# A change to a kernel

A Trainium2 kernel in raw Bass. Each change is traced through the code before it is run; then its result is given, and at the end why.

## The inputs

From the reference program:

~~~python
D_MODEL = 1024
BATCH = 1
SEQ = 1024
DEPTH = 2
DEC_BATCH = 1
DEC_SEQ = 64
PAST_LEN = 256
CHUNK = 64
MIX_W = D_MODEL
W_A = MIX_W // 2
W_B = MIX_W - W_A
HD_A = 64
N_HEADS_A = W_A // HD_A
N_KV_A = 2
N_IDX = 4
IDX_DIM = 64
MAX_TOPK = 256
HD_B = 128
N_HEADS_B = W_B // HD_B
Q_BLOCK = 128
ROPE_THETA = 10000.0
EPS = 1e-6
IDX_SCALE = (IDX_DIM ** -0.5) * (N_IDX ** -0.5)
IN_SIZES = (W_A, N_KV_A * HD_A, N_KV_A * HD_A, W_A,
            N_IDX * IDX_DIM, IDX_DIM, N_IDX,
            W_B, W_B, W_B, W_B)
IN_W = sum(IN_SIZES)
kernel_name = 'hymba_dsa_retention_stream_step'
_drawn_inputs = setup_inputs
def setup_inputs(seed: int = 0) -> dict:
    key = jax.random.key(seed)
    ks = jax.random.split(key, 16)
    f32 = jnp.float32
    D = D_MODEL
    return {
        'x_prompt': jax.random.normal(ks[0], (BATCH, SEQ, D), f32),
        'x_sample': jax.random.normal(ks[1], (DEC_BATCH, DEC_SEQ, D), f32),
        'cache_k_a': jax.random.normal(ks[2], (DEPTH, DEC_BATCH, PAST_LEN, N_KV_A, HD_A), f32),
        'cache_v_a': jax.random.normal(ks[3], (DEPTH, DEC_BATCH, PAST_LEN, N_KV_A, HD_A), f32),
        'cache_kidx_a': jax.random.normal(ks[4], (DEPTH, DEC_BATCH, PAST_LEN, IDX_DIM), f32),
        'state_s_b': 0.5 * jax.random.normal(ks[5], (DEPTH, DEC_BATCH, N_HEADS_B, HD_B, HD_B), f32),
        'c_prompt': jax.random.normal(ks[6], (BATCH, D), f32),
        'c_sample': jax.random.normal(ks[7], (DEC_BATCH, D), f32),
        'w_ada': 0.5 * (D ** -0.5) * jax.random.normal(ks[8], (DEPTH, D, 3 * D), f32),
        'b_ada': 0.02 * jax.random.normal(ks[9], (DEPTH, 3 * D), f32),
        'g_pre': 1.0 + 0.05 * jax.random.normal(ks[10], (DEPTH, D), f32),
        'w_in': (D ** -0.5) * jax.random.normal(ks[11], (DEPTH, D, IN_W), f32),
        'w_out': (MIX_W ** -0.5) * jax.random.normal(ks[12], (DEPTH, MIX_W, D), f32),
        'g_post': 1.0 + 0.05 * jax.random.normal(ks[13], (DEPTH, D), f32),
    }
def setup_inputs(seed=0):
    import zlib
    import numpy as np
    out = dict(_drawn_inputs(seed))
    spreads = {}
    factors = {}
    for name, (base, spread) in spreads.items():
        noise = np.random.default_rng([zlib.crc32(name.encode()), seed]).standard_normal(out[name].shape)
        drawn = base * np.exp(spread * noise) if base else spread * noise
        out[name] = __import__('jax').numpy.asarray(drawn.astype(out[name].dtype))
    for name, factor in factors.items():
        out[name] = (out[name] * factor).astype(out[name].dtype)
    return out
~~~

## The kernel

This version passes the check below. Parts that the changes do not touch are left out, as marked.

~~~python
from contextlib import ExitStack
import numpy as np
import concourse.bass as bass
from concourse import mybir
ALU = mybir.AluOpType
ACT = mybir.ActivationFunctionType
F32 = mybir.dt.float32
F32R = mybir.dt.float32r
BF16 = mybir.dt.bfloat16
I32 = mybir.dt.int32
P = 128
D = 1024
KT = D // P
DEPTH = 2
SEQ = 1024
DEC = 64
PAST = 256
PT_ = SEQ // P
NT = PT_ + 1
SAMPLE = PT_
# ... lines 21 to 38 left out
NCH = len(KIND)
STEPS = DEPTH * NCH * NT
RET0, GATE, ATT0, OUT0, OUT1 = 1, 5, 6, 8, 9
# ... lines 42 to 53 left out
def step_of(l, c, t):
    return (l * NCH + c) * NT + t
def lct(g):
    return g // (NCH * NT), g // NT % NCH, g % NT
# ... lines 58 to 86 left out
SCORE_COLS = score_offset(NT)
# ... lines 88 to 103 left out
    for g, last in ((i + 1, False), (i + 2, True)):
# ... lines 105 to 178 left out
    before = sum(n for k, n in ADA_QUOTA.items() if k < g)
# ... lines 180 to 199 left out
    turns, logits = ["vec"], []
# ... lines 201 to 235 left out
RAWS = 3
# ... lines 237 to 280 left out
    def wait_taken(self, eng, key):
        slot, turn = self.place(key)
        eng.wait_ge(self.taken[slot], turn + 1)
# ... lines 284 to 287 left out
class Stores:
    def __init__(self, sem):
        self.sem, self.issued = sem, 0
    def add(self, dma):
        dma.then_inc(self.sem, 16)
        self.issued += 16
# ... lines 294 to 296 left out
def build(nc, x_prompt, x_sample, cache_k_a, cache_v_a, cache_kidx_a, state_s_b, c_prompt, c_sample,
# ... lines 298 to 301 left out
    with ExitStack() as ctx:
        def sb(name, shape, dt=F32):
            return ctx.enter_context(nc.sbuf_tensor(name, shape, dt))
        def sem(name):
            return ctx.enter_context(nc.semaphore(name))
        ret_dram = nc.dram_tensor("ret_dram", (NT, P, 512), F32, kind="Internal").ap()
        att_dram = nc.dram_tensor("att_dram", (NT, P, 512), F32, kind="Internal").ap()
# ... lines 309 to 320 left out
        U = sb("U", [P, 6016])
# ... lines 322 to 330 left out
        pre_scale = sb("pre_scale", [P, DEPTH, KT, 2])
        pre_shift = sb("pre_shift", [P, DEPTH, KT, 2])
        post_gate = sb("post_gate", [P, DEPTH, KT, 2])
# ... lines 334 to 388 left out
        gate_rows = [U[:, 4096:5120], probsT_more[:, 1024:2048]]
        y1 = [U[:, 5120:5632], probs_last[:, 0:512]]
        y0 = score[:, 0:SCORE_COLS].rearrange("p (t n) -> p t n", t=NT)
# ... lines 392 to 405 left out
        proj = [bank("proj0"), bank("proj1")]
# ... lines 407 to 409 left out
        ada_banks = proj + logit_banks
# ... lines 411 to 440 left out
        proj_taken = sem("proj_taken")
# ... lines 442 to 456 left out
        pv_done = sem("pv_done")
        out_full = sem("out_full")
        out_taken = sem("out_taken")
        ret_out = sem("ret_out")
        gate_scaled = sem("gate_scaled")
# ... lines 462 to 467 stand in the diff
        input_rooted = sem("input_rooted")
        diagonal_ready = sem("diagonal_ready")
        masks_done = sem("masks_done")
        last_squared = sem("last_squared")
        dve_done = sem("dve_done")
# ... lines 473 to 482 left out
        turns = Ring(turn_banks, TURN_AT, turn_full, turn_taken)
# ... lines 484 to 496 left out
        def x_slot(n):
            return n % 3
        def x_before(n):
            return [m for m in range(n) if x_slot(m) == x_slot(n)]
        def xt(n):
            return third_input if n < NT and x_slot(n) == 2 else xt_slots[x_slot(n)]
# ... lines 503 to 508 left out
        def wait_x(eng, n):
            eng.wait_ge(x_landed[x_slot(n)], 16 * (len(x_before(n)) + 1))
# ... lines 511 to 543 left out
        def _(sp):
            def load_x(src_p, src_s, n, t):
                if t == SAMPLE:
                    sp.dma_start(xt(n)[0:DEC, :], src_s).then_inc(x_landed[x_slot(n)], 16)
                else:
                    sp.dma_start(xt(n), src_p).then_inc(x_landed[x_slot(n)], 16)
# ... lines 550 to 553 left out
            def load_raw(n):
# ... lines 555 to 557 left out
                dst = w_raw[:, n % RAWS, :]
                l, c, k = s // KT // NCH, s // KT % NCH, s % KT
                src = w_in[l, k * P:(k + 1) * P, :]
                if KIND[c] == "idx":
                    dma = sp.dma_start(dst[:, 0:324], src[:, Q_I:Q_B])
                elif KIND[c] == "ret":
                    part = src[:, Q_B:G_END].rearrange("p (s h n) -> p s h n", s=4, h=NHB)
                    dma = sp.dma_start(dst.rearrange("p (s n) -> p s n", s=4), part[:, :, c - RET0, :])
                elif KIND[c] == "gate":
                    dma = sp.dma_start(dst, src[:, G_A:Q_I])
                elif KIND[c] == "att":
                    n_ = c - ATT0
                    sp.dma_start(dst[:, 0:256], src[:, 256 * n_:256 * (n_ + 1)]).then_inc(raw_landed[n % RAWS], 16)
                    kv = src[:, K_A:G_A].rearrange("p (s h n) -> p s h n", s=2, h=NKV)
                    dma = sp.dma_start(dst[:, 256:384].rearrange("p (s n) -> p s n", s=2), kv[:, :, n_, :])
                else:
                    a = (c - OUT0) * 512
                    dma = sp.dma_start(dst, w_out[l, k * P:(k + 1) * P, a:a + 512])
# ... lines 576 to 598 left out
            for dst, src in ((cos_b, t_cos_b), (sin_b, t_sin_b), (causal, t_causal)):
                sp.dma_start(dst[:], src).then_inc(tables_landed, 16)
# ... lines 601 to 610 left out
            x_stores = [Stores(s) for s in x_stored]
            for i in range(-1, STEPS + 2):
                while raw < len(RAW) and i + 2 < STEPS and RAW[raw] in \
                        [("w", weight_slice(g)) for g in (i + 1, i + 2) if g < STEPS]:
# ... lines 615 to 622 left out
                if kind(i) in ("idx", "att"):
# ... lines 624 to 627 left out
                    if kind(i) == "idx":
                        dst = ki_prompt[l, 0, t * P:(t + 1) * P, :] if t < SAMPLE else ki_sample[l, 0]
                    else:
                        h = c - ATT0
                        dst = k_prompt[l, 0, t * P:(t + 1) * P, h, :] if t < SAMPLE else k_sample[l, 0, :, h, :]
                        blk = t if t < SAMPLE else SAMPLE_BLOCK
                        vdst = v_prompt[l, 0, t * P:(t + 1) * P, h, :] if t < SAMPLE else v_sample[l, 0, :, h, :]
                        value_stores.add(sp.dma_start(vdst, values[0:n, h, blk, :]))
                    key_stores[ROPE[i] % 2].add(sp.dma_start(dst, src[0:n, :]))
                if kind(i + 1) in ("idx", "att") and lct(i + 1)[2] == 2:
# ... lines 638 to 645 left out
                    if kind(i + 1) == "att":
                        sp.wait_ge(proj_taken, i + 2)
# ... lines 648 to 650 left out
                if kind(i + 1) == "ret" and lct(i + 1)[2] == 4:
                    l, c, _ = lct(i + 1)
                    if c > RET0:
                        sp.wait_ge(out_full, RET[i + 1] // NT * NT)
                        logits.wait_taken(sp, ("kv", step_of(l, c - 1, SAMPLE)))
# ... lines 656 to 659 left out
                if kind(j) == "ret" and lct(j)[2] in (SAMPLE - 1, SAMPLE):
                    l, c, t = lct(j)
                    logits.wait_taken(sp, ("kv", j))
                    dst = s_prompt if t < SAMPLE else s_sample
                    state_stores.add(sp.dma_start(dst[l, 0, c - RET0], state_out[:, int(t == SAMPLE), :]))
                j = i - 3
                if roots_ret(i - 1) is not None:
# ... lines 667 to 670 left out
                    ret_stores.add(sp.dma_start(ret_dram[t - 2:t + 1, :, a:a + P].rearrange("t p n -> p t n"),
                                                o_raw[:, o:o + 3, :]))
                if kind(i) == "gate":
                    l, c, t = lct(i)
                    sp.wait_ge(proj_taken, i + 1)
                    gate_stores[t % 2].add(sp.dma_start(gates_dram[t], gate_a[:, t % 2, :]))
                if kind(i - 3) == "att":
# ... lines 678 to 681 left out
                    if t < SAMPLE:
                        att_stores[n % 2].add(sp.dma_start(att_dram[t, :, a:a + 256], att_out[:, n % 2, :]))
                    else:
                        dst = att_dram[t, :, a:a + 256].rearrange("p (s n) -> p s n", n=P)[:, :, 0:DEC]
                        src = att_out[:, n % 2, 0:P].rearrange("p (s n) -> p s n", n=DEC)
                        att_stores[n % 2].add(sp.dma_start(dst, src))
# ... lines 688 to 706 left out
                if 0 <= g < STEPS and lct(g)[1] == OUT0:
# ... lines 708 to 711 left out
                        sp.wait_ge(mix_low_ready, l * NT + t)
                    sp.dma_start(by_slice(mixed[0], t), by_slice(att_dram[t], t)).then_inc(mixed_landed[0], 16)
                    if t:
                        turns.wait_full(sp, ("mix", l, t - 1, 1))
                    sp.dma_start(mixed[1], ret_dram[t]).then_inc(mixed_landed[1], 16)
# ... lines 717 to 728 stand in the diff
                    x_stores[x_slot(n)].wait(sp)
                    m = x_before(n)[-1]
                    m = min(m, DEPTH * NT - 1)
                    if turned_raw(m // NT, m % NT):
                        turns.wait_full(sp, ("h", m // NT, m % NT, 1))
# ... lines 734 to 742 left out
            for st in (value_stores, ret_stores, state_stores, *att_stores, *gate_stores, *key_stores, *x_stores):
                st.wait(sp)
        @block.tensor
        def _(pe):
# ... lines 747 to 750 left out
            def ada_columns(out, row):
                for q in range(4):
                    ins = nc.tensor.matmul(out[:, 2 * q:2 * q + 2], row[:, q * P:(q + 1) * P], cols[:, 4, 0:2],
# ... lines 754 to 760 left out
            def project(g, quarter):
# ... lines 762 to 770 left out
                if quarter == 0:
                    if g >= 2:
                        pe.wait_ge(proj_taken, g - 1)
                per = KT // QUARTERS
                for k in range(quarter * per, (quarter + 1) * per):
# ... lines 776 to 778 left out
                    out = proj[g % 2][:, 0:w]
# ... lines 780 to 887 left out
            pe.wait_ge(rows_landed, 16 * (4 + 3 * DEPTH))
            nv_rows = 2 * KT + DEPTH * 40
# ... lines 890 to 893 left out
            def turn_input(l, t):
                pe.wait_ge(diagonal_ready, diagonal_ordinal(l, t) + 1)
                n = tokens(t)
                for u in (0, 1):
                    key = ("h", l, t, u)
                    turns.wait_free(pe, key)
                    for b in range(4):
                        k = 4 * u + b
                        ins = nc.tensor.matmul(turns.bank(key)[:, b * P:(b + 1) * P],
                                               xt(l * NT + t)[0:n, k * P:(k + 1) * P], diagonal(l, t)[0:n, :],
# ... lines 904 to 926 left out
            for i in range(-1, STEPS + 2):
                for q in range(QUARTERS):
                    if i + 1 < STEPS:
# ... lines 930 to 938 left out
                    if q == group_quarter(i) and 0 <= i < STEPS and ada_group(i) is not None:
# ... lines 940 to 963 left out
                if gate_spread(i):
                    l, s = gate_spread(i)
                    pe.wait_ge(mods_ready, 1)
                    for u in (0, 1):
                        key = ("gg", l, s, u)
                        turn(key, [post_gate[:, l, 4 * u + b, s:s + 1].to_broadcast([P, P]) for b in range(4)])
        @block.scalar
        def _(act):
            for dst, src in ((ident, t_ident), (cols, t_cols)):
                act.dma_start(dst[:], src).then_inc(rows_landed, 16)
# ... lines 974 to 977 left out
            for l in range(DEPTH):
# ... lines 979 to 983 left out
            nv_rows = 2 * KT + DEPTH * 40
# ... lines 985 to 988 left out
            turns.take(nc.scalar.activation(vec[:, 0:nv_rows], turns.bank("vec")[:, 0:nv_rows], ACT.Copy), "vec")
            squared = []
            def square(src, total, signal, value, dump):
                if squared:
                    act.wait_ge(*squared[-1])
                nc.scalar.activation(dump, src, ACT.Square, scale=D ** -0.5, accum_out=total).then_inc(signal, 1)
                squared.append((signal, value))
            def split_weights(s):
# ... lines 997 to 1002 left out
                nc.scalar.activation(w_hi[:, s % WS, 0:w], w_raw[:, n % RAWS, 0:w], ACT.Copy).then_inc(w_hi_ready, 1)
            def split_hidden(l, t):
                if l:
                    act.wait_ge(proj_done, step_of(l - 1, OUT1, t) + 1)
                for u in (0, 1):
                    turns.wait_taken(act, ("h", l, t, u))
                    nc.scalar.activation(high_half(t, u), by_slice(xn(l, t)[:, u * 512:(u + 1) * 512], t),
                                         ACT.Copy).then_inc(h_hi_ready, 1)
            def take_projection(g):
                l, c, t = lct(g)
                act.wait_ge(proj_done, g + 1)
                src = proj[g % 2]
                if kind(g - 1) == "idx" and kind(g) == "ret":
                    act.wait_ge(proj_taken, g)
                if t == SAMPLE:
# ... lines 1018 to 1021 left out
                    nc.scalar.activation(sample_low[:, 0:w], src[DEC:P, 0:w], ACT.Copy).then_inc(low_copied, 1)
                    act.wait_ge(sample_summed, g // NT + 1)
                if kind(g) in ("idx", "ret", "att"):
# ... lines 1025 to 1029 left out
                    dst = rows[:, ro % 4, :]
                if kind(g) == "idx":
# ... lines 1032 to 1035 left out
                    if t == SAMPLE:
                        nc.scalar.activation(w_idx[0:DEC, t % 4, :], src[0:DEC, 320:324], ACT.Copy, scale=IDX_SCALE)
                        nc.scalar.activation(w_idx[DEC:P, t % 4, :], src[0:DEC, 320:324], ACT.Copy,
                                             scale=IDX_SCALE).then_inc(index_weights_ready, 1)
                    else:
                        nc.scalar.activation(w_idx[:, t % 4, :], src[:, 320:324], ACT.Copy,
                                             scale=IDX_SCALE).then_inc(index_weights_ready, 1)
                elif kind(g) == "ret":
# ... lines 1044 to 1050 left out
                    nc.scalar.activation(dst[:, 0:384], src[:, 0:384], ACT.Copy).then_inc(proj_taken, 1)
                elif kind(g) == "gate":
# ... lines 1053 to 1056 left out
                    nc.scalar.activation(gate_a[:, t % 2, :], src[:], ACT.Silu).then_inc(proj_taken, 1)
                elif kind(g) == "att":
                    blk = t if t < SAMPLE else SAMPLE_BLOCK
                    nc.scalar.activation(values[:, c - ATT0, blk, :], src[:, 320:384], ACT.Copy)
                    nc.scalar.activation(dst[:, 0:320], src[:, 0:320], ACT.Copy).then_inc(proj_taken, 1)
                else:
                    half = c - OUT0
                    if half == 0:
                        dst = y0[:, t, :]
                        if t == 0:
                            act.wait_ge(neg_ready, heads_through(g - 3))
                    else:
                        dst = y1[t % 2]
                        if t >= 2:
# ... lines 1071 to 1077 stand in the diff
            def square_x(n):
                t = n % NT
                for u in (0, 1):
                    src = xt(n)[:, u * 512:(u + 1) * 512]
                    square(src.rearrange("p (k n) -> p k n", n=P) if n < NT else src, squares[:, t + XLAG, 1, u:u + 1], x_squared, 2 * n + u + 1,
                           h_lo[:, 4 * u:4 * u + 4, (SAMPLE - 1) * P:SAMPLE * P] if n < NT else square_dump)
            def take_turn(g):
# ... lines 1085 to 1087 left out
                if kind(g) == "ret":
# ... lines 1089 to 1091 left out
                    turns.take(nc.scalar.activation(qkT[:, r % 3, :], src[:, 0:256], ACT.Copy), ("q", g))
# ... lines 1093 to 1096 left out
                    nc.scalar.activation(k_dec[:, r % 2, :], turned[:, ROPE[g] % 2, P:2 * P], ACT.Copy,
# ... lines 1098 to 1103 left out
                if t < SAMPLE:
                    nc.scalar.activation(queries[:, HILO[g] % 2], each, ACT.Copy)
                elif kind(g) == "idx":
                    nc.scalar.activation(queries[:, HILO[g] % 2].rearrange("p h (c n) -> p h c n", n=DEC),
                                         each[:, :, 0:DEC].unsqueeze(2).to_broadcast([P, 2, 2, DEC]), ACT.Copy)
                else:
                    nc.scalar.activation(queries[:, HILO[g] % 2, 0, :].rearrange("p (h n) -> p h n", n=DEC),
                                         each[:, :, 0:DEC], ACT.Copy)
                ring.take(nc.scalar.activation(keys[:, blk * P:(blk + 1) * P], src[:, 256:384], ACT.Copy), ("q", g))
            def take_cache(g):
# ... lines 1114 to 1117 left out
                turns.take(nc.scalar.activation(keys[:, SAMPLE_KEYS:SAMPLE_KEYS + PAST],
                                                turns.bank(("cache", g))[:, 0:PAST], ACT.Copy), ("cache", g))
            def take_probs(n):
                g, h = head(n)
                for p, (a, m) in enumerate(att_parts(g)):
# ... lines 1123 to 1127 left out
                    turns.take(nc.scalar.activation(probsT[2 * (u % 2) + h % 2][:, h // 2, 0:m], turns.bank(key)[:, 0:m],
                                                    ACT.Copy), key)
            def copy_out(g):
# ... lines 1131 to 1134 left out
                nc.scalar.activation(out_T[:, 0:w], out_bank[:, 0:w], ACT.Copy).then_inc(out_taken, 1)
# ... lines 1136 to 1178 left out
            def late(g):
                if kind(g) == "ret":
# ... lines 1181 to 1184 left out
                    nc.scalar.activation(o_raw[:, r % 6, :], out_bank[:, 0:P], ACT.Copy,
                                         scale=cols[:, 0, lct(g)[1] - RET0:lct(g)[1] - RET0 + 1]).then_inc(out_taken, 1)
            relu_count = [0]
            def copy_group(n):
                grp = FIRST_GROUPS[n]
                act.wait_ge(ada_used, KT * (n + 1))
                nc.scalar.activation(ada_rows[grp], ada_banks[grp][:], ACT.Copy).then_inc(ada_rows_ready, 1)
            def split_half(u):
                turns.wait_taken(act, ("h", 0, 0, u))
                nc.scalar.activation(high_half(0, u), by_slice(xn(0, 0)[:, u * 512:(u + 1) * 512], 0),
                                     ACT.Copy).then_inc(h_hi_ready, 1)
# ... lines 1196 to 1212 left out
            for i in range(-1, STEPS + 2):
                if i < 0:
                    split_hidden(0, 1)
                if i + 1 < STEPS:
                    if weight_slice(i + 1) is not None:
                        split_weights(weight_slice(i + 1))
                for q in range(QUARTERS):
                    if q == 0:
                        late(i - 2)
                        if 0 <= i < STEPS and tested_bit(i) is not None:
                            test_bit(i)
                    if q == QUARTERS - 1 and mixed_turn(i):
                        l, t = mixed_turn(i)
                        act.wait_ge(proj_done, step_of(l, OUT0 - 1, t) + 1)
                        act.wait_ge(mixed_landed[0], 16 * (l * NT + t + 1))
                        nc.scalar.activation(high_half(t, 0), by_slice(mixed[0], t), ACT.Copy).then_inc(mix_hi_ready, 1)
                        key = ("mix", l, t, 1)
                        turns.wait_full(act, key)
                        nc.scalar.activation(high_half(t, 1), by_slice(turns.bank(key)[:], t),
                                             ACT.Copy).then_inc(mix_hi_ready, 1)
# ... lines 1233 to 1240 left out
                    if q == TURN_QUARTER and last_residual(i):
                        l = lct(i)[0] - 1
                        act.wait_ge(x_new, l * NT + SAMPLE + 1)
                        square_x(x_ordinal(l, SAMPLE))
                if i + 1 < STEPS and ada_group(i + 1) is not None:
# ... lines 1246 to 1251 left out
                    nc.scalar.activation(ada_row(n), spare[:], ACT.Copy).then_inc(ada_copied, 1)
# ... lines 1253 to 1259 left out
                if kind(i) == "out" and lct(i)[1] == OUT1 and lct(i)[0] + 1 < DEPTH:
                    l, c, t = lct(i)
                    if t < SAMPLE:
                        act.wait_ge(x_new, l * NT + t + 1)
# ... lines 1264 to 1280 left out
        def _(pool):
# ... lines 1282 to 1301 left out
            def gate_retained(g):
                r = RET[g]
                a, b = r % 6 - 2, r % 9 - 2
                unit = ret_units.pop(0)
                pool.wait_ge(rstd_ready, unit + 1)
# ... lines 1307 to 1311 left out
                nc.gpsimd.tensor_tensor(o_raw[:, a:a + 3, :], o_raw[:, a:a + 3, :], gate_b[:, b:b + 3, :],
                                        ALU.mult).then_inc(ret_out, 1)
            def input_diagonal(l, t):
# ... lines 1315 to 1317 left out
                nc.gpsimd.tensor_scalar(input_mean[:, s, :], q[:, 0:1], q[:, 1:2], EPS, ALU.add,
                                        ALU.add).then_inc(input_summed, 1)
# ... lines 1320 to 1325 left out
                nc.gpsimd.tensor_scalar(diagonal(l, t), ident[:], input_root[:, s, :], None,
                                        ALU.mult).then_inc(diagonal_ready, 1)
            nc.gpsimd.memset(silu_c, 0.0).then_inc(ada_zeroed, 1)
            def norm_x(l, t):
# ... lines 1330 to 1336 left out
                nc.gpsimd.tensor_scalar(xn(l, t), xt(n), rstd[:, (roots[0] - 1) % 2, 1:2], None,
                                        ALU.mult).then_inc(xn_ready, 1)
            nc.gpsimd.memset(minus_half[:], -0.5).then_inc(consts_set, 1)
            pool.wait_ge(consts_set, 1)
            pool.wait_ge(rows_landed, 16 * (4 + 3 * DEPTH))
# ... lines 1342 to 1376 left out
        def _(dve):
            done = [0]
            last = [None]
            def do(ins):
                ins.then_inc(dve_done, 1)
                done[0] += 1
                last[0] = (dve_done, done[0])
                return done[0]
            def signal(ins, sem_, value):
                ins.then_inc(sem_, 1)
                last[0] = (sem_, value)
# ... lines 1388 to 1391 left out
            def fence():
                if last[0] is not None:
                    dve.wait_ge(*last[0])
# ... lines 1395 to 1408 left out
            def root(unit, col):
                return rstd[:, unit % 2, col:col + 1]
            def rope(g):
# ... lines 1412 to 1422 left out
                else:
                    dve.wait_ge(proj_taken, g + 1)
# ... lines 1425 to 1428 left out
                ins = nc.vector.tensor_tensor(by_sin[:, 0:w].rearrange("p (h s n) -> p h s n", s=2, n=half),
# ... lines 1430 to 1445 left out
            def weigh_relus(g, q):
                t = lct(g)[2]
                dst = scores(t)
                parts = key_parts(valid_keys(t))
                for h, p in dots_at(g + 1, q):
# ... lines 1451 to 1458 left out
                    else:
                        dve.wait_ge(relu_used, weighed[p])
                        ins = nc.vector.scalar_tensor_tensor(acc, src, w, acc, ALU.mult, ALU.add)
# ... lines 1462 to 1473 left out
            def count_pass(n):
# ... lines 1475 to 1488 left out
                if b == 0:
                    do(nc.vector.tensor_scalar(rej[:, 0:ND], cnt[:, 0:ND], float(TOPK), -1.0, ALU.is_lt, ALU.mult))
                    fence()
                    do(nc.vector.tensor_scalar(cand[:, 0:ND], rej[:, 0:ND], 1 << 30, None, ALU.bitwise_xor))
                else:
                    do(nc.vector.tensor_scalar(rej[:, 0:ND], cnt[:, 0:ND], float(TOPK), float(1 << (31 - b)),
                                               ALU.is_lt, ALU.mult))
                    fence()
                    do(nc.vector.scalar_tensor_tensor(cand[:, 0:ND], rej[:, 0:ND], (1 << (31 - b)) >> 1, cand[:, 0:ND],
                                                      ALU.bitwise_xor, ALU.bitwise_xor))
            def settle_bit(g):
# ... lines 1500 to 1502 left out
                for t in ON_ACT:
                    at, most = slice(COLUMN[t], COLUMN[t] + 1), float(valid_keys(t) - 2 * TOPK)
                    if b == 0:
                        do(nc.vector.tensor_scalar(rej[:, at], cnt[:, at], most, -1.0, ALU.is_gt, ALU.mult))
                    else:
                        do(nc.vector.tensor_scalar(rej[:, at], cnt[:, at], most, float(bit), ALU.is_gt, ALU.mult))
                fence()
                for t in ON_ACT:
# ... lines 1511 to 1513 left out
                    else:
                        ins = nc.vector.scalar_tensor_tensor(cand[:, at], rej[:, at], bit >> 1, cand[:, at],
                                                             ALU.bitwise_xor, ALU.bitwise_xor)
                    signal(ins, bit_settled, tests_before(l, b, t) + 1)
            def settle_value(t):
# ... lines 1519 to 1521 left out
                fence()
                do(nc.vector.tensor_scalar(above[:, 0:n], s, at, 0.0, ALU.is_gt, ALU.add, accum_out=more))
                fence()
                do(nc.vector.tensor_scalar(up, more, float(TOPK), None, ALU.is_ge))
                fence()
                do(nc.vector.tensor_scalar(sign, up, -2.0, 1.0, ALU.mult, ALU.add))
                do(nc.vector.tensor_scalar(outside[:, 0:n], above[:, 0:n], up, -HUGE, ALU.not_equal, ALU.mult))
                fence()
                do(nc.vector.scalar_tensor_tensor(inside[:, 0:n], s, sign, outside[:, 0:n], ALU.mult, ALU.add))
                fence()
                do(nc.vector.tensor_reduce(best, inside[:, 0:n], mybir.AxisListType.X, ALU.max))
                fence()
                do(nc.vector.tensor_tensor(at, best, sign, ALU.mult))
            def finish_mask(t, sample_step):
# ... lines 1536 to 1539 left out
                fence()
                do(nc.vector.tensor_scalar(le, s, at, 0.0, ALU.is_le, ALU.add, accum_out=ties[:, 0:1]))
                do(nc.vector.tensor_scalar(eq, s, at, BIG, ALU.is_equal, ALU.mult))
                fence()
                do(nc.vector.tensor_scalar(ties[:, 1:2], ties[:, 0:1], float(TOPK) - extra(t) - n, BIG, ALU.add, ALU.mult))
                do(nc.vector.tensor_tensor_scan(od, eq, eq, 0.0, ALU.add, ALU.max))
                if sample_step is not None:
                    sum_sample(sample_step)
                fence()
                do(nc.vector.scalar_tensor_tensor(eq, od, ties[:, 1:2], eq, ALU.is_le, ALU.mult))
                fence()
                if t == SAMPLE:
                    do(nc.vector.memset(mask(t)[:, n:blocks_of(t)[1] * P], -BIG))
                signal(nc.vector.scalar_tensor_tensor(mask(t)[:, 0:n], le, -BIG, eq, ALU.mult, ALU.add),
                       masks_done, lct_masks[0] + 1)
                lct_masks[0] += 1
            def retain(g):
# ... lines 1557 to 1563 left out
                take(logits, nc.vector.scalar_tensor_tensor(attm[:, r % 2, :], logits.bank(("att", g))[:, 0:P],
                                                            cols[:, 1, h:h + 1], causal[:], ALU.mult, ALU.mult),
# ... lines 1566 to 1570 left out
                else:
# ... lines 1572 to 1583 left out
                    ins = nc.vector.scalar_tensor_tensor(after, before, keep, kv, ALU.mult, ALU.add)
                take(logits, ins, ("kv", g))
            def measure_retained(g):
# ... lines 1587 to 1589 left out
                do(nc.vector.bn_stats(bn6[:, r % 6, :], o_raw[:, r % 6, :]))
                fence()
                do(nc.vector.bn_aggr(mean_var[:, r % 6, :], bn6[:, r % 6, :]))
                if t % 3 == 2:
                    a = r % 6 - 2
                    fence()
                    to_roots(nc.vector.tensor_scalar(means[:, means_slot(), 0:3],
                                                                   mean_var[:, a:a + 3, 1], EPS, None, ALU.add))
            def row_maxima(g, q):
                t = lct(g)[2]
                parts = att_parts(g)
                for h, p in dots_at(g + 1, q):
# ... lines 1602 to 1606 left out
                    if p:
                        fence()
# ... lines 1609 to 1611 left out
                    take(att_logits, nc.vector.tensor_tensor_reduce(
                        probs[n % 4][:, a:a + m], att_logits.bank(key)[:, 0:m], mask(t)[:, a:a + m], 1.0,
                        row_max[:, n % 4, p - 1:p] if p else LOWEST, ALU.add, ALU.max, row_max[:, n % 4, p:p + 1]), key)
                    if p == len(parts) - 1:
                        fence()
                        signal(nc.vector.tensor_scalar(neg_max[:, n % 4:n % 4 + 1], row_max[:, n % 4, p:p + 1],
                                                       -ATT_SCALE, None, ALU.mult), neg_ready, n + 1)
            def scale_gate(g):
                n, heads = ATT[g], heads_of(g)
                dve.wait_ge(probs_ready, heads_through(g))
                do(nc.vector.reciprocal(inv_sum[:, 0:heads], row_sum[:, n % 3, 0:heads]))
                dve.wait_ge(gate_landed[n % 2], 16 * sum(GROUP // heads_of(k) for k in ATT if ATT[k] % 2 == n % 2 and k <= g))
                fence()
                gate = gate_in[:, n % 2, 0:HD * heads].rearrange("p (h e) -> p h e", e=HD)
                signal(nc.vector.tensor_tensor(gate, gate, inv_sum[:, 0:heads].unsqueeze(2).to_broadcast([P, heads, HD]),
                                               ALU.mult), gate_scaled, n + 1)
            def finish_attention(g):
# ... lines 1629 to 1633 left out
                take(turns, nc.vector.tensor_tensor(att_out[:, n % 2, 0:w], turns.bank(("o", g))[:, 0:w], out_T[:, 0:w],
                                                    ALU.mult), ("o", g))
            def take_hidden(l, t, halves=(0, 1)):
# ... lines 1637 to 1639 left out
                else:
                    dve.wait_ge(half_ready, halves[-1] + 1)
                if turned_raw(l, t) and t >= xns(l):
                    dve.wait_ge(h_lo_ready, hidden_half(l, t - xns(l), 1) + 1)
                for u in halves:
                    key = ("h", l, t, u)
                    turns.wait_full(dve, key)
                    for b in range(4):
                        k = 4 * u + b
                        ins = nc.vector.tensor_scalar(xn(l, t)[:, k * P:(k + 1) * P], turns.bank(key)[:, b * P:(b + 1) * P],
                                                      pre_scale[:, l, k, s:s + 1], pre_shift[:, l, k, s:s + 1],
                                                      ALU.mult, ALU.add)
                        if b < 3:
                            do(ins)
                    take(turns, ins, key)
            def lower_mixed(l, t):
                dve.wait_ge(mix_hi_ready, hidden_half(l, t, 0) + 1)
                signal(nc.vector.tensor_tensor(low_half(t, 0), by_slice(mixed[0], t), high_half(t, 0).bitcast(F32),
                                               ALU.subtract), mix_low_ready, l * NT + t + 1)
                key = ("mix", l, t, 1)
                dve.wait_ge(mix_hi_ready, hidden_half(l, t, 1) + 1)
                take(turns, nc.vector.tensor_tensor(low_half(t, 1), by_slice(turns.bank(key)[:], t),
                                                    high_half(t, 1).bitcast(F32), ALU.subtract), key)
            def sum_sample(g):
                w = WIDTH[g // NT % NCH]
# ... lines 1665 to 1687 stand in the diff
            def both(ap):
                return ap.to_broadcast([P, KT, 2])
            def modulate(l, src, a, what, dst):
                sums = src[:, 2 * a:2 * a + 2 * KT].rearrange("p (k s) -> p k s", s=2)
                return nc.vector.tensor_tensor(dst[:, l], sums, both(column(l, 0)[:, what * KT:(what + 1) * KT, :]), ALU.add)
            def modulate_group(n):
# ... lines 1694 to 1696 left out
                dst = (pre_shift, pre_scale, post_gate)[what][:, l, k:k + 4, :]
                bias = column(l, 0)[:, what * KT + k:what * KT + k + 4, :].to_broadcast([P, 4, 2])
                turns.wait_full(dve, key)
                fence()
                take(turns, nc.vector.tensor_reduce(
                    ada_sums[:], turns.bank(key)[:].rearrange("p (k g n) -> p k n g", g=4, n=32)[:, :, 0:2, :],
                    mybir.AxisListType.X, ALU.add), key)
                fence()
                do(nc.vector.tensor_tensor(dst, ada_sums[:], bias, ALU.add))
            def take_group(i):
                if 0 <= i < STEPS and ada_group(i) is not None:
                    modulate_group(ada_group(i))
                    if ada_group(i) == len(ADA_GROUPS) - 1:
                        fence()
                        do(nc.vector.scalar_tensor_tensor(pre_scale[:, 1], pre_scale[:, 1], 1.0, both(column(1, 1)),
                                                          ALU.add, ALU.mult))
                        do(nc.vector.tensor_tensor(post_gate[:, 0], post_gate[:, 0], both(column(0, 2)), ALU.mult))
                        signal(nc.vector.tensor_tensor(post_gate[:, 1], post_gate[:, 1], both(column(1, 2)), ALU.mult),
# ... lines 1715 to 1721 left out
            def modulate_half(u):
                k = slice(4 * u, 4 * u + 4)
                dve.wait_ge(ada_turned, 2 * u + 2)
                for what, dst in ((0, pre_shift), (1, pre_scale)):
                    at = 16 * what + 8 * u
                    bias = column(0, 0)[:, what * KT + 4 * u:what * KT + 4 * u + 4, :].to_broadcast([P, 4, 2])
                    ins = nc.vector.tensor_tensor(dst[:, 0, k, :],
                                                  out_bank[:, at:at + 8].rearrange("p (k s) -> p k s", s=2), bias, ALU.add)
                    if what == 1 and u == 1:
                        signal(ins, out_taken, 1)
                    else:
                        do(ins)
                fence()
                signal(nc.vector.scalar_tensor_tensor(pre_scale[:, 0, k, :], pre_scale[:, 0, k, :], 1.0,
                                                      column(0, 1)[:, k, :].to_broadcast([P, 4, 2]),
                                                      ALU.add, ALU.mult), half_ready, u + 1)
# ... lines 1738 to 1741 left out
            take_hidden(0, 1)
            dve.wait_ge(tables_landed, 16 * 3)
            kept = []
            for i in range(-1, STEPS + 2):
                if roots_first(i):
# ... lines 1747 to 1752 stand in the diff
                    unit = mean_squares(t, lo, hi)
                for l, t in hidden_turns(i - 1):
                    if l and kind(i) != "idx":
                        take_hidden(l, t)
                if kind(i) != "idx":
# ... lines 1758 to 1762 left out
                if 0 <= j < STEPS and tested_bit(j) is not None:
                    settle_bit(j)
                for q in range(QUARTERS):
                    if q == 0 and kind(i) in ("idx", "ret", "att"):
                        rope(i)
                    if q == 0:
# ... lines 1769 to 1774 stand in the diff
                            take_hidden(l, t, (q,))
                    if kind(j) == "idx":
                        weigh_relus(j, q)
                    if kind(j) == "ret" and q == 1:
# ... lines 1779 to 1787 left out
                if mixed_turn(i):
                    lower_mixed(*mixed_turn(i))
                if kind(i) == "idx":
                    take_group(i)
                behind = passes_here[half:]
# ... lines 1793 to 1798 stand in the diff
                kept = []
                if kind(i + 1) == "ret" and lct(i + 1)[2] == SAMPLE:
                    behind, kept = behind[:2], behind[2:]
                for n in behind[1:]:
                    count_pass(n)
                if 0 <= j < STEPS and settled_tile(j) is not None:
                    settle_value(settled_tile(j))
                if kind(j) in ("ret", "gate"):
                    if final_tile(j) is not None:
                        finish_mask(final_tile(j), i + 2 if lct(i + 2)[2] == SAMPLE else None)
                        if final_tile(j) == SEARCHED[0]:
                            for t in range(SEARCHED[0]):
                                do(nc.vector.memset(mask(t), 0.0))
                                fence()
                                do(nc.vector.memset(mask(t)[0:CHUNK, (t + 1) * P - CHUNK:(t + 1) * P], -BIG))
# ... lines 1814 to 1819 stand in the diff
    ang = np.arange(SEQ, dtype=np.float32)[:, None] * inv.astype(np.float32)[None, :]
    cos, sin = (f(ang).astype(np.float32) for f in (np.cos, np.sin))
    return [np.ascontiguousarray(cos.reshape(PT_, P, half).transpose(1, 0, 2)),
            np.ascontiguousarray(np.stack([-sin, sin], 1).reshape(PT_, P, 2, half).transpose(1, 0, 2, 3))]
def decay_columns():
# ... lines 1825 to 1837 left out
OUTS = [(1, SEQ, D), (1, DEC, D),
        (DEPTH, 1, SEQ, NKV, HD), (DEPTH, 1, SEQ, NKV, HD), (DEPTH, 1, SEQ, HD), (DEPTH, 1, NHB, P, P),
        (DEPTH, 1, DEC, NKV, HD), (DEPTH, 1, DEC, NKV, HD), (DEPTH, 1, DEC, HD), (DEPTH, 1, NHB, P, P)]
# ... lines 1841 to 1855 left out
~~~

## The check

Each version is built for the chip and then run in the instruction-level simulator with its race detector on. The run must end, and the outputs must be finite and agree with the reference within bounds. A version can fail by a data race, a semaphore race, a deadlock, NaN or inf, wrong values, a read of memory that it has not written, or a refusal by the build. The simulator fills memory that was never written with NaN and refuses most reads of bytes that still belong to an earlier tile.

## Change 1, to the kernel above

~~~diff
--- before.py
+++ after.py
@@ -462,6 +462,7 @@
         mix_low_ready = sem("mix_low_ready")
         y_squared = sem("y_squared")
         x_new = sem("x_new")
+        x_half = sem("x_half")
         x_squared = sem("x_squared")
         xn_ready = sem("xn_ready")
         input_summed = sem("input_summed")
@@ -717,12 +718,16 @@
                 if kind(i) == "out" and lct(i)[1] == OUT1:
                     l, c, t = lct(i)
                     n = x_ordinal(l, t)
-                    sp.wait_ge(x_new, l * NT + t + 1)
                     if l == DEPTH - 1:
                         dst = y_prompt[0, t * P:(t + 1) * P, :] if t < SAMPLE else y_sample[0]
                     else:
                         dst = x_dram[t] if t < SAMPLE else x_dram[t, 0:DEC, :]
                     src = xt(n) if t < SAMPLE else xt(n)[0:DEC, :]
+                    if i == STEPS - 1:
+                        sp.wait_ge(x_half, 1)
+                        x_stores[x_slot(n)].add(sp.dma_start(dst[:, 0:512], src[:, 0:512]))
+                        dst, src = dst[:, 512:1024], src[:, 512:1024]
+                    sp.wait_ge(x_new, l * NT + t + 1)
                     x_stores[x_slot(n)].add(sp.dma_start(dst, src))
                 for l, t in residual_loads(i):
                     n = x_ordinal(l, t)
@@ -1071,7 +1076,6 @@
                             act.wait_ge(x_new, l * NT + t - 1)
                     if g == STEPS - 1:
                         square(src[:], squares[:, t, 0, half:half + 1], last_squared, 1, square_dump)
-                        nc.scalar.activation(dst, src[:], ACT.Copy).then_inc(proj_taken, 1)
                     else:
                         nc.scalar.activation(dst, src[:], ACT.Copy)
                         square(src[:], squares[:, t, 0, half:half + 1], proj_taken, g + 1, square_dump)
@@ -1665,23 +1669,32 @@
                 dve.wait_ge(low_copied, g // NT + 1)
                 out = proj[g % 2][0:DEC, 0:w]
                 signal(nc.vector.tensor_tensor(out, out, sample_low[:, 0:w], ALU.add), sample_summed, g // NT + 1)
+            def gate_output(l, t):
+                s, last = int(t == SAMPLE), step_of(l, OUT1, t) == STEPS - 1
+                row, y = gate_rows[s], y1[t % 2]
+                if not last:
+                    dve.wait_ge(proj_taken, step_of(l, OUT1, t) + 1)
+                turns.wait_taken(dve, ("gg", l, s, 0))
+                turns.wait_taken(dve, ("gg", l, s, 1))
+                fence()
+                do(nc.vector.tensor_tensor(y0[:, t, :], y0[:, t, :], row[:, 0:512], ALU.mult))
+                do(nc.vector.tensor_tensor(y, proj[(STEPS - 1) % 2][:] if last else y, row[:, 512:1024], ALU.mult))
             def add_residual(l, t, unit, parts=(0, 1)):
                 n = x_ordinal(l, t)
-                s = int(t == SAMPLE)
-                x, row, y = xt(n), gate_rows[s], y1[t % 2]
+                x, y = xt(n), y1[t % 2]
                 if 0 in parts:
-                    dve.wait_ge(proj_taken, step_of(l, OUT1, t) + 1)
-                    turns.wait_taken(dve, ("gg", l, s, 0))
-                    turns.wait_taken(dve, ("gg", l, s, 1))
                     dve.wait_ge(rstd_ready, unit + 1)
-                    do(nc.vector.scalar_tensor_tensor(y0[:, t, :], y0[:, t, :], root(unit, 0), row[:, 0:512],
-                                                      ALU.mult, ALU.mult))
-                    do(nc.vector.scalar_tensor_tensor(y, y, root(unit, 0), row[:, 512:1024], ALU.mult, ALU.mult))
                     wait_x(dve, n)
                     fence()
-                    do(nc.vector.tensor_tensor(x[:, 0:512], x[:, 0:512], y0[:, t, :], ALU.add))
+                    ins = nc.vector.scalar_tensor_tensor(x[:, 0:512], y0[:, t, :], root(unit, 0), x[:, 0:512],
+                                                         ALU.mult, ALU.add)
+                    if step_of(l, OUT1, t) == STEPS - 1:
+                        signal(ins, x_half, 1)
+                    else:
+                        do(ins)
                 if 1 in parts:
-                    signal(nc.vector.tensor_tensor(x[:, 512:1024], x[:, 512:1024], y, ALU.add), x_new, l * NT + t + 1)
+                    signal(nc.vector.scalar_tensor_tensor(x[:, 512:1024], y, root(unit, 0), x[:, 512:1024],
+                                                          ALU.mult, ALU.add), x_new, l * NT + t + 1)
             def column(l, which):
                 a = 2 * KT + 40 * l + (0, 24, 32)[which]
                 return vec[:, a:a + (24, 8, 8)[which]].unsqueeze(2)
@@ -1747,6 +1760,7 @@
                     l, t, lo, hi = roots_first(i)
                     if lo == 0:
                         if i == STEPS - 1:
+                            gate_output(l, t)
                             dve.wait_ge(last_squared, 1)
                         else:
                             dve.wait_ge(proj_taken, i + 1)
@@ -1769,6 +1783,7 @@
                         for n in kept + passes_here[:half]:
                             count_pass(n)
                     if q == 0 and last_residual(i):
+                        gate_output(lct(i)[0] - 1, SAMPLE)
                         add_residual(lct(i)[0] - 1, SAMPLE, unit)
                     if i >= 0 and kind(i) == "idx" and q < 2:
                         for l, t in hidden_turns(i - 1):
@@ -1793,6 +1808,7 @@
                 for n in behind[:1]:
                     count_pass(n)
                 if i + 1 == STEPS - 1:
+                    gate_output(DEPTH - 1, SAMPLE - 1)
                     add_residual(DEPTH - 1, SAMPLE - 1, unit, (0,))
                 if i + 1 < STEPS and lct(i + 1)[2] == SAMPLE and kind(i + 1) != "gate":
                     sum_sample(i + 1)
@@ -1814,6 +1830,8 @@
                 if roots_first(i):
                     l, t, lo, hi = roots_first(i)
                     if not last_residual(i + 1):
+                        if i + 1 < STEPS - 1:
+                            gate_output(l, t)
                         add_residual(l, t, unit, (1,) if i + 1 == STEPS - 1 else (0, 1))
 def rope_tables(half):
     inv = np.float32(10000.0) ** (-np.arange(half, dtype=np.float32) * np.float32(2.0) / np.float32(2 * half))
~~~

### Trace

1. Hunks in order.
 - A semaphore `x_half` is added.
 - SP: only for `i == STEPS - 1`, the final store is split into columns 0:512 (after `x_half`) and 512:1024 (after `x_new`).
 - ACT: at `g == STEPS - 1` the copy of `proj` into `y1` goes, and with it that step's `proj_taken` increment.
 - DVE: a new `gate_output` multiplies `y0[:, t, :]` and `y1[t % 2]` by `gate_rows[s]`, taking `proj` directly in the last step. `add_residual` now does `y * root + x`.
 - Four call sites of `gate_output` are added: at `roots_first` with `lo == 0`, at `last_residual`, at `i + 1 == STEPS - 1`, and in the tail of the loop.

2. Numbers. `OUT1` is 9 and is the last chunk of a layer, so NCH is 10, NT is 9 and STEPS is 180. The last step is 179 = step_of(1, 9, 8), with bank `proj[179 % 2]` = `proj[1]`, matching `proj[(STEPS - 1) % 2]`. Its `y` is `y1[0]`, `n` is 17 and the x slot is 2.

3. Does each tile get `gate_output` exactly once before `add_residual`?
 - Ordinary tile, for example layer 0, t=0: the tail has `not last_residual(i + 1)` and `i + 1 < 179`, so gate then residual.
 - Layer 0 sample: the `last_residual(i)` branch calls both in sequence, and the tail of the step before skips it.
 - Tile (1, 7): at i=178, `i + 1 == STEPS - 1` gives the gate and part 0. The tail has `i + 1 < STEPS - 1` as 179 < 179, false, so no second gate, and part 1 runs.
 - Tile (1, 8): at i=179 the gate runs at the top under `lo == 0`. The tail has 180 < 179 false, and parts (0, 1) run.
 The body of `roots_first` is left out, but the old code's wait on `last_squared` sat under the same `lo == 0`, so the last step takes that branch if that wait was ever used. Each count is one.

4. Who still needs the lost increment? `proj_taken` now ends at 179. The PE waits for `g - 1`, at most 178. The SP waits belong to att and gate steps, all below 179. ACT waits only at the step from idx to ret. DVE at i=179 waits on `last_squared`, and `gate_output` skips its wait by `if not last`. `rope` covers no out step. No printed wait asks for 180, so nothing hangs there.

5. With that wait skipped, what orders `y0[:, 8, :]` after ACT's copy? That copy belongs to step 170. At i=178 `gate_output(1, 7)` waits `proj_taken` for step_of(1, 9, 7) + 1 = 179, earlier on the same DVE queue. The increment of step 170 comes from the square following the copy on ACT, whose queue the Trainium skill calls strict FIFO. The read is covered.

6. What orders the DVE read of `proj[1]` after the PE's matmuls? At i=178, `sum_sample(179)` runs, because `lct(179)[2] == SAMPLE` and its kind is out. It waits `low_copied`, which ACT raises only after `proj_done` reached 180. DVE then adds into rows 0:64 and signals `sample_summed`. The tail's `add_residual(1, 7, unit, (1,))` follows, and `gate_output` fences on the latest signal, `x_new`. A wait and an intervening DVE instruction stand between the in-place sum and its reader, so the read-after-write is held. Rows 64:128 hold finite PE results, as the old full `src[:]` copy also read.

7. Can the PE overwrite the bank? There is no step 181 to use `proj[1]`, since `project` runs only for `i + 1 < STEPS`. The bank is free of later projections.

8. ACT reads `proj[1]` too: `square(src[:], ..., last_squared, 1, square_dump)` runs after `sample_summed`. DVE reads it before `dve.wait_ge(last_squared, 1)`. Are the two ordered? They are not: both only follow `sample_summed`. No byte is written by either, so there is no data hazard, yet the Trainium skill's PSUM page says a ScalarE read and a VectorE read of one bank and quadrant in the same cycles raise a collision. Distance on the queues: after `sum_sample`, DVE runs the 512-column part 1 of tile 7, a fence, and the 512-column `y0` multiply before touching `proj[1]`. By the 1x rate that is over a microsecond. ACT's square starts from `sample_summed` and needs roughly 0.186 + 0.833 × 512 ns, about 0.6 µs. The windows probably do not meet, though no semaphore forbids it. Whether the check flags two unordered reads is not shown. This one stays open.

9. Does the in-place scaling spoil another reader? The squares come from `src` in PSUM, not from `y0` or `y1`. For t >= 2 ACT rewrites `y1[t % 2]` only after `x_new >= l * NT + t - 1`, which is `add_residual(l, t - 2)` done, later than its gate. For t=8 DVE itself writes `y1[0]`, whose last user, tile 6 on the same engine, is covered by the fence in `gate_output`. Clean.

10. Fences in `add_residual`: part 0 waits `rstd_ready` and the x load, then fences after both multiplies. Part 1 reads `y` behind that same fence, also for tile (1, 7), where part 1 comes later. The x halves are disjoint.

11. Operand rules. `tensor_tensor(y, proj, row)` has one PSUM input and an fp32 SBUF output. `scalar_tensor_tensor` takes two SBUF tensors at partition 0 and a [P, 1] root. Writing x over its own input covers identical addresses. All legal. Algebra: (y·row)·root + x equals the old result up to rounding.

12. The `gg` waits: for the final sample tile they now come before `last_squared` rather than after. ACT's taking of those keys is in left-out lines. Step 179's square depends on `sample_summed`, already issued at i=178, so this earlier stop adds no printed cycle.

13. SP: `x_half` is incremented only when step_of equals 179, once, and waited at 1. The first DMA reads columns 0:512 while DVE may write 512:1024, which is disjoint. The second waits `x_new >= 18`. Both add 16 to the same `Stores`, whose final wait counts the full sum. Rows 0:64 match `y_sample[0]`.

14. Weighing. No missing producer, double scaling or unmet wait appears. The riskiest access is the DVE read of `proj[1]`, closed for data by `dve.wait_ge(low_copied, g // NT + 1)` together with the fence. The residual risk is the unordered pair of reads of that bank by ACT and DVE, which would be B if reported. The forecast is that the version will pass.

Verdict before the run: it passes the check (chance of passing: 70 in 100).

### Result

The version failed with a data race.

~~~text
PsumBankConflict: PSUM bank conflict (core 0): DVE READ(proj1) and the earlier Activation READ(proj1) both use PSUM bank 1, partitions 0-31, and nothing orders them: the earlier instruction is Activation instruction #1563 and engine DVE is only synchronized with Activation instructions through #1562.
Prior Instruction I-16033 : ACT Activation wait:S[proj_taken]>=179 out=[dt.bfloat16@rows_set:[[3072, 128], [1, 512]], dt.float32@squares_set+33:[[44, 128], [1, 1]]] in=[dt.float32@proj1_set:[[512, 128], [1, 512]], 0, 0.03125, 0] func=ActivationFunctionType.Square  update:S[last_squared]++1
Current Instruction I-22252 : DVE TensorTensor out=[dt.float32@U_set+5120:[[6016, 128], [1, 512]]] in=[dt.float32@proj1_set:[[512, 128], [1, 512]], dt.float32@probsT_more_set+1536:[[3072, 128], [1, 512]]] op=AluOpType.mult  update:S[dve_done]++1
~~~

## Trying a fix

Step 8 found it: the prior instruction is ACT's Square of `proj1` raising `last_squared`, the current one is `gate_output`'s multiply into U+5120, which is `y1[0]`. The repair can put the `last_squared` wait before that PSUM read; the `y0` multiply may stay ahead of it.

~~~diff
--- before.py
+++ after.py
@@ -1679,4 +1679,6 @@
                 fence()
                 do(nc.vector.tensor_tensor(y0[:, t, :], y0[:, t, :], row[:, 0:512], ALU.mult))
+                if last:
+                    dve.wait_ge(last_squared, 1)
                 do(nc.vector.tensor_tensor(y, proj[(STEPS - 1) % 2][:] if last else y, row[:, 512:1024], ALU.mult))
             def add_residual(l, t, unit, parts=(0, 1)):
~~~

The Square raises `last_squared` on completion, so DVE reads the bank only afterwards. ACT's Square needs `proj_taken` at 179 and `sample_summed`, both supplied before DVE reaches step 179, and DVE already waited for the same count just after `gate_output`, so no new cycle should arise. The later wait becomes redundant and harmless. The remaining risk is a second fault hidden behind this one, perhaps in the split store or a left-out line, which seems small. Chance of passing: 90 in 100.

The patched version passed the check.

The run confirms that a `last_squared` wait ahead of the second multiply is enough for the check; it was not run on a chip. This cures the fault, since the read now follows the square's completion. That multiply can no longer run beside ACT's square; the direct read of `proj`, the early `y0` multiply and the split store of the change remain. By the printed calls the multiply could also stand after `mean_squares`, before `add_residual`.

## Why change 1 failed

The deciding rule is on the Trainium skill's PSUM page: VectorE and ScalarE reads of one bank and quadrant must not overlap. Before the change, DVE waited for ACT's copy and read `y1` in SBUF; its one printed access to that bank for the last step, in `sum_sample`, preceded the square through `sample_summed`. The page measured colliding reads returning wrong data with error 1004; whether this timing makes them meet was not run.

The trace in hindsight. Step 8 found the pair and then let it go. It wrote "No byte is written by either, so there is no data hazard", although the PSUM page it cites says that colliding reads, two reads included, mostly get wrong data. It then leaned on durations ("The windows probably do not meet"), which order nothing. Its remark "Whether the check flags two unordered reads is not shown" was true of the printed check; the message shows that the detector reports such a pair.

Step 14 repeats the slip: the `low_copied` wait and the fence order DVE after the PE and after its own in-place sum, not after ACT's square. The printed call order, `gate_output(l, t)` immediately before `dve.wait_ge(last_squared, 1)`, showed what was missing.

Step 4's "ACT waits only at the step from idx to ret" is too narrow: `square` also waits on `squared[-1]`, and the message shows the last square waiting on `proj_taken`; that wait is still met. Step 2's "`n` is 17" rests on no printed line: `x_ordinal` is left out, and `m = min(m, DEPTH * NT - 1)` would have nothing to clip if the ordinals ended at 17. The numbering that fits `xt(l * NT + t)` in `turn_input` as the input of layer `l` gives 26, which is also slot 2. The counts in steps 2 and 4 of 180 steps, bank 1 and `proj_taken` ending at 179 hold; step 3's count of calls also rests on the left-out bodies of `roots_first` and `last_residual`.

To carry over. When a change adds or moves an engine's access to a PSUM bank, as here by reading the bank in place of an SBUF copy, find the wait or chain of waits that orders it against every other engine's access to that bank and quadrant, reads included; estimated durations do not replace that order.
